# A change to a kernel

A Trainium2 kernel in raw Bass. Each change is traced through the code before it is run; then its result is given, and at the end why.

## The inputs

From the reference program:

~~~python
D_MODEL = 1024
BATCH = 1
SEQ = 512
DEPTH = 1
GRID_W = 64
CTX_LEN = 256
H_RET = 4
RET_DK = 128
RET_DV = 128
RET_W = H_RET * RET_DV
H_GDN = 4
GDN_DK = 128
GDN_DV = 128
GDN_W = H_GDN * GDN_DV
SHORT_CONV = 3
CHUNK = 128
ROPE_BASE = 10000.0
N_STATE = 2 * RET_W + 2 * GDN_W + 4 * H_GDN
N_QUERY = 2 * RET_W + 2 * GDN_W + 2 * D_MODEL
N_IN = N_STATE + N_QUERY
N_EXPERTS = 64
TOP_K = 8
N_GROUPS = 8
TOPK_GROUPS = 4
D_EXPERT = 256
D_SHARED = 256
ROUTED_SCALE = 2.5
EXPERT_BLOCK = 128
EPS = 1e-6
D_MIX = D_MODEL
CONV_CH = D_MIX // 2
CONV_WIDTH = 31
N_HEADS = 8
HEAD_DIM = (D_MIX - CONV_CH) // N_HEADS
ATTN_W = N_HEADS * HEAD_DIM
NA_ROWS = 8
NA_COLS = 16
QB_W = 16
KB_W = 32
N_EXPERTS_2 = 16
D_EXPERT_2 = 2048
EC_FACTOR = 2
N_MOD = 6
NEG_INF = -1e30
W_IN_COLS = 2 * CONV_CH + 3 * ATTN_W
_drawn_inputs = setup_inputs
def setup_inputs(seed=0):
    out = dict(first_inputs(seed))
    for name, value in second_inputs(seed + 1).items():
        if name != "x":
            out[name + "_2"] = value
    return out
def setup_inputs(seed=0):
    import zlib
    import numpy as np
    out = dict(_drawn_inputs(seed))
    spreads = {}
    factors = {'norm_mix_post': 3.65,
     'norm_ffn_post': 5.486,
     'ret_gn_w': 4.362,
     'gdn_norm_w': 4.1,
     'ctx_2': 3.268,
     'b_mod_2': 4.5,
     'norm_mix_g_2': 8.0,
     'conv_b_2': 8.0,
     'conv_ln_g_2': 8.0,
     'conv_ln_b_2': 8.0,
     'rpb_2': 8.0,
     'norm_ffn_g_2': 8.0}
    for name, (base, spread) in spreads.items():
        noise = np.random.default_rng([zlib.crc32(name.encode()), seed]).standard_normal(out[name].shape)
        drawn = base * np.exp(spread * noise) if base else spread * noise
        out[name] = jnp.asarray(drawn.astype(out[name].dtype))
    for name, factor in factors.items():
        out[name] = (out[name] * factor).astype(out[name].dtype)
    return out
~~~

## The kernel

This version passes the check below. Parts that the changes do not touch are left out, as marked.

~~~python
from contextlib import ExitStack
import concourse.bass as bass
import numpy as np
from concourse import mybir
ALU = mybir.AluOpType
ACT = mybir.ActivationFunctionType
F32 = mybir.dt.float32
I32 = mybir.dt.int32
U32 = mybir.dt.uint32
AX = mybir.AxisListType.X
EPS = 1e-6
NX, NC = 4, 2
# ... lines 13 to 51 left out
    cols, at = {}, 0
# ... lines 53 to 78 left out
    def up(self, *step):
        self.n += self.unit
        assert self.total is None or self.n <= self.table[step], (step, self.n)
        if self.total is None:
            self.table[step] = self.n
        return self.sem, self.unit
    def at(self, *step):
        return self.sem, self.table[step] if self.total is not None else 0
    def now(self):
        return self.sem, self.n
# ... lines 89 to 107 left out
        self.arena, self.at, self.hi = arena, lo, hi
# ... lines 109 to 121 left out
class Kernel:
    W = 53100
    def __init__(self, nc, ctx, I, out):
        self.nc, self.I, self.out = nc, I, out
        self.S = Signals(nc, ctx)
        self.arena = ctx.enter_context(nc.sbuf_tensor("arena", [128, self.W], F32))
        self.ps = [ctx.enter_context(nc.psum_tensor(f"b{i}", [128, 512], F32)) for i in range(8)]
        cst = Area(self.arena, 0, self.W)
        self.CT = cst(NCONST)
        self.C = {k: self.CT[:, a:a + n] for k, (a, n) in CCOLS.items()}
        self.ident = self.C["ident"]
        self.C["iota64"] = self.C["iota"][:, 0:64]
        self.X0 = cst.at
        self.X = cst(4096).rearrange("p (t d) -> p t d", t=4)
        self.R0 = cst.at
        self.G1, self.A2, self.S2, self.G2 = cst(1024), cst(1024), cst(1024), cst(1024)
# ... lines 138 to 141 left out
        self.HT = ar(8 * 768).rearrange("p (k n) -> p k n", k=8)
# ... lines 143 to 155 left out
    def tiny(self, n):
        self.small_at += n
        assert self.small_at <= 1024
        return self.small[:, self.small_at - n:self.small_at]
class Norm:
    def __init__(self, K, name, tiles, bufs, trash, ssc, dstT, banks, shared=True):
        self.shared = shared
        self.K, self.name, self.tiles, self.bufs, self.trash = K, name, tiles, bufs, trash
        self.ssc, self.dstT, self.banks = ssc, dstT, banks
        S = K.S
        self.mm, self.dve, self.act, self.pool = S("norm_mm"), S("norm_dve"), S("norm_act"), S("norm_pool")
    def bank(self, i, half):
        return self.K.ps[self.banks[(2 * i + half) % len(self.banks)]]
    def square(self, e, i):
        n, r = self.name, self.ssc[:, i:i + 1]
        e.wait_ge(*self.act.now())
        e.activation(self.trash, self.tiles[i][0], ACT.Square, accum_out=r).then_inc(*self.act.up(n, "sq", i))
        e.wait_ge(*self.act.at(n, "sq", i))
        e.activation(r, r, ACT.Sqrt, bias=self.K.eps, scale=1.0 / 1024).then_inc(*self.act.up(n, "rms", i))
    def scale(self, e, i):
        n, nb, r = self.name, len(self.bufs), self.ssc[:, i:i + 1]
        src, A, _, _ = self.tiles[i]
        e.wait_ge(*self.act.at(n, "rms", i))
        e.reciprocal(r, r).then_inc(*self.dve.up(n, "rms", i))
        e.wait_ge(*self.dve.at(n, "rms", i))
        if i >= nb:
            e.wait_ge(*self.mm.at(n, i - nb, 1))
        e.scalar_tensor_tensor(out=self.bufs[i % nb], in0=src, scalar=r, in1=A, op0=ALU.mult, op1=ALU.mult).then_inc(*self.dve.up(n, "scaled", i))
    def shift(self, e, i):
        n, b = self.name, self.bufs[i % len(self.bufs)]
        e.wait_ge(*self.dve.at(n, "scaled", i))
        e.tensor_tensor(b, b, self.tiles[i][2], ALU.add).then_inc(*(self.pool if self.shared else self.dve).up(n, "row", i))
    def row(self, e, i):
        e.wait_ge(*(self.pool if self.shared else self.dve).at(self.name, "row", i))
    def transpose(self, e, i):
        n, nb, N = self.name, len(self.bufs), len(self.banks)
        self.row(e, i)
        for half in range(2):
            before = 2 * i + half - N
            if before >= 0:
                e.wait_ge(*(self.dve if self.shared and before % 2 else self.act).at(n, *self.last(before % 2), before // 2))
# ... lines 197 to 207 left out
    def out_dve(self, e, i):
        n, col = self.name, self.tiles[i][3]
        e.wait_ge(*self.mm.at(n, i, 1))
        e.tensor_copy(self.dstT[:, 4:8, col:col + 128], heads(self.bank(i, 1)[:, :])).then_inc(*self.dve.up(n, "out", i))
# ... lines 212 to 226 left out
    def shifts(self, e):
        for i in range(len(self.tiles)):
            self.shift(e, i)
# ... lines 230 to 238 left out
class Rows:
    def __init__(self, K, name, rows, gains, banks):
        self.K, self.name, self.rows, self.gains, self.banks = K, name, rows, gains, banks
        S = K.S
        self.mm, self.dve, self.act = S("rows_mm"), S("rows_dve"), S("rows_act")
# ... lines 244 to 262 left out
    def take_dve(self, e, n):
        dst, _, _, gain, plus = self.rows[n]
        if gain is not None:
            for h in range(2):
                cs = slice(h * 512, (h + 1) * 512)
# ... lines 268 to 276 left out
def first_rows(K):
    S, C, I, ps, msb, HT = K.S, K.C, K.I, K.ps, K.msb, K.HT
    rows_at = K.area(K.R0, K.R0 + 4096)
    hb, trash = [rows_at(1024) for _ in range(3)], rows_at(1024)
# ... lines 281 to 287 left out
    mm, dve, act_ = S("first_mm"), S("first_dve"), S("first_act")
    tiles = [K.X[:, i, :] for i in range(4)] + [cx[:, i, :] for i in range(2)]
    K.first = dve
# ... lines 291 to 294 left out
    def sp(e):
        e.dma_start(K.scT[0], I["cT"]).then_inc(*came_c.up())
        e.dma_start(K.X[:, 0:2, :], x_rows[:, 0:2, :]).then_inc(*came_t[0].up("x", 0))
# ... lines 298 to 301 left out
    def act(e):
        e.dma_start(K.X[:, 2:4, :], x_rows[:, 2:4, :]).then_inc(*came_t[1].up("x", 1))
        e.dma_start(cx, I["ctx"].rearrange("(t p) d -> p t d", p=128)).then_inc(*came_t[2].up("x", 2))
        e.dma_start(modcol, I["modcol"]).then_inc(*came_b.up("first"))
# ... lines 306 to 310 left out
        for i in range(6):
# ... lines 312 to 314 left out
            e.activation(trash, tiles[i], ACT.Square, accum_out=r).then_inc(*act_.up("sq", i))
            e.wait_ge(*act_.at("sq", i))
            e.activation(r, r, ACT.Sqrt, bias=K.eps, scale=1.0 / 1024).then_inc(*act_.up("rms", i))
# ... lines 318 to 326 left out
    def out_act(e, i):
        e.wait_ge(*mm.at("T", i, 0))
        e.activation(HT[:, 0:4, i * 128:i * 128 + 128], heads(bank(i, 0)[:, :]), ACT.Copy).then_inc(*act_.up("out", i))
    def out_dve(e, i):
        e.wait_ge(*mm.at("T", i, 1))
        e.tensor_copy(HT[:, 4:8, i * 128:i * 128 + 128], heads(bank(i, 1)[:, :])).then_inc(*dve.up("out", i))
    def dve_(e):
# ... lines 334 to 349 left out
        e.wait_ge(*came_b.at("first"))
# ... lines 351 to 393 left out
def projections(K):
    S, C, I, ps, HT = K.S, K.C, K.I, K.ps, K.HT
    ar = K.area(K.keep1)
    K.FM = FM = ar(12 * 772).rearrange("p (b n) -> p b n", b=12)
    K.RK = RK = ar(3072).rearrange("p (t n) -> p t n", t=6)
    K.RV = RV = ar(3072).rearrange("p (t n) -> p t n", t=6)
    K.RQ = RQ = ar(2048).rearrange("p (t n) -> p t n", t=4)
    GABf = ar(96)
    K.GAB = GABf.rearrange("p (t n) -> p t n", t=6)
    K.keep2 = ar.at
# ... lines 404 to 410 left out
    K.lg, K.alog, K.dtb = lgs[:, 0:8], lgs[:, 8:16], lgs[:, 16:24]
    came_w = [S.dma("win0"), S.dma("win1")]
    came_ab, came_cw, came_lg = S.dma("wab"), S.dma("convw"), S.dma("decays")
    mm, dve, act_, pool_ = S("proj_mm"), S("proj_dve"), S("proj_act"), S("proj_pool")
    K.proj_act, K.proj_dve, K.proj_pool, K.came_lg = act_, dve, pool_, came_lg
    SC = 128.0 ** -0.5
    groups = []
    for ci, (kind, b0) in enumerate((("g", 0), ("v", 4), ("q", 8)), 1):
# ... lines 419 to 439 left out
    def pe(e):
        for i, (kind, ci, dst, where, _) in enumerate(groups):
            if i == 1:
                e.wait_ge(*K.first.at("tokens", 1, 7))
# ... lines 444 to 455 left out
            for k in range(8):
# ... lines 457 to 460 left out
                elif kind in "gvq":
                    f, lo, n = where
                    if i == 0:
                        e.wait_ge(*K.first.at("tokens", 0, k))
# ... lines 465 to 471 left out
    def take_act(e, i):
        e.wait_ge(*mm.at(i))
        e.activation(groups[i][2], ps[i % 8][:, 0:width(i)], ACT.Copy,
                     scale=SC if groups[i][0] == "rk" else 1.0).then_inc(*act_.up("out", i))
# ... lines 476 to 478 left out
    def act(e):
        e.wait_ge(*K.first.at("tokens", 1, 7))
# ... lines 481 to 488 left out
    def dve_(e):
        e.wait_ge(*K.first.at("tokens", 1, 7))
# ... lines 491 to 512 left out
    def pool(e):
        e.wait_ge(*K.first.at("tokens", 1, 7))
# ... lines 515 to 518 left out
    K.wrq, K.came_wrq = wr[0], came_w[0]
    K.rope_k = Rope(K, "k", RK)
    K.rope_q = Rope(K, "q", RQ)
    return pe, dve_, act, pool, sp
class Rope:
    def __init__(self, K, name, M):
        C, S = K.C, K.S
# ... lines 526 to 531 left out
    def dve(self, e):
# ... lines 533 to 537 left out
        e.tensor_tensor(self.t1, u[2], u[1], ALU.subtract).then_inc(*v.up(n, "first"))
# ... lines 539 to 544 left out
class ModRows:
    def __init__(self, K, mring, mres):
        S, I = K.S, K.I
        self.K, self.mring = K, mring
# ... lines 549 to 554 left out
        self.mm, self.dve = S("modrow_mm"), S("modrow_dve")
# ... lines 556 to 597 left out
def by_heads(K):
    S, FM, ps = K.S, K.FM, K.ps
    ar = K.area(K.keep2)
    ar(128), ar(36)
    K.KT = KT = ar(3072).rearrange("p (h n) -> p h n", h=4)
    K.QT = QT = ar(2048).rearrange("p (h n) -> p h n", h=4)
    K.KM = KM = ar(3072).rearrange("p (t n) -> p t n", t=6)
    K.VM = VM = ar(3072).rearrange("p (t n) -> p t n", t=6)
    K.keep3 = ar.at
# ... lines 607 to 609 left out
    SC = 128.0 ** -0.5
    mm, dve, act_, pool_ = S("heads_mm"), S("heads_dve"), S("heads_act"), S("heads_pool")
    K.heads_mm, K.heads_dve, K.heads_act, K.heads_pool = mm, dve, act_, pool_
# ... lines 613 to 653 left out
    def act(e):
        e.wait_ge(*K.proj_dve.end())
        for i in range(len(groups)):
            if i == N_TM:
                for name, r in (("k", rk), ("q", rq)):
                    e.wait_ge(*dve.at("sum", name))
                    e.activation(r, r, ACT.Sqrt, bias=K.eps, scale=1.0).then_inc(*act_.up("sqrt", name))
# ... lines 661 to 664 left out
    def l2(e, name, M, tiles, r):
        n = tiles * 4
        m3 = M.rearrange("p t (h d) -> p (t h) d", h=4)
        e.wait_ge(*pool_.at("sq", name))
        e.tensor_reduce(r, sqs[:, 0:n * 128].rearrange("p (a d) -> p a d", d=128), AX, ALU.add).then_inc(*dve.up("sum", name))
# ... lines 670 to 689 left out
    def pool(e):
        e.wait_ge(*mm.at(N_TM - 1))
        e.wait_ge(*K.proj_act.end())
        for name, M, tiles, last in (("k", KM, 6, 11), ("q", GQ, 4, 15)):
# ... lines 694 to 697 left out
            if name == "q":
                e.wait_ge(*dve.at("sum", "k"))
            e.tensor_tensor(sqs[:, 0:n * 128].rearrange("p (a d) -> p a d", d=128), m3, m3, ALU.mult).then_inc(*pool_.up("sq", name))
# ... lines 701 to 709 left out
def retention(K):
    S, C, ps = K.S, K.C, K.ps
# ... lines 712 to 722 left out
    K.keep4 = ar.at
    ra = K.area(K.R0, K.R0 + 4096)
    K.RO = RO = ra(2048).rearrange("p (t n) -> p t n", t=4)
    K.GO = ra(2048).rearrange("p (t n) -> p t n", t=4)
# ... lines 727 to 729 left out
    K.LA = LA = K.tiny(48).rearrange("p (t n) -> p t n", t=6)
    K.BE = BE = K.tiny(48).rearrange("p (t n) -> p t n", t=6)
# ... lines 732 to 734 left out
    mm, dve, act_, pool_ = S("ret_mm"), S("ret_dve"), S("ret_act"), S("ret_pool")
    K.ret = (mm, dve, act_, pool_)
    orders = ((4, 5, 0, 1, 2, 3), (5, 4, 3, 2, 1, 0))
# ... lines 738 to 740 left out
    bank = {g: ps[i % 7] for i, g in enumerate(groups)}
# ... lines 742 to 785 left out
    def act(e):
        all_of(e, K.heads_mm, K.heads_dve, K.rope_q.v)
        e.wait_ge(*K.came_lg.at())
        for h in range(4):
            e.activation(DT[:, h, :], C["dist"], ACT.Exp, scale=lg[:, h:h + 1]).then_inc(*act_.up("dt", h))
            e.activation(tmpd[:, h, :], C["dist"], ACT.Exp, scale=lg[:, 4 + h:5 + h]).then_inc(*act_.up("tmpd", h))
        for h in range(8):
            e.activation(QD[:, h, :], C["row1" if h < 4 else "row128"], ACT.Exp, scale=lg[:, h:h + 1]).then_inc(*act_.up("qd", h))
        e.wait_ge(*dve.at("kd"))
        e.activation(KD, KD, ACT.Exp).then_inc(*act_.up("kd"))
        e.activation(CD, lg, ACT.Exp, scale=128.0).then_inc(*act_.up("cd"))
# ... lines 797 to 805 left out
        e.activation(w1, w1, ACT.Exp, scale=-1.0).then_inc(*act_.up("exp"))
# ... lines 807 to 815 left out
        e.tensor_tensor(DT, DT, per_col(C["up"], 4), ALU.mult).then_inc(*dve.up("dt", 0))
# ... lines 817 to 885 left out
def delta_rule(K):
    S, C, ps = K.S, K.C, K.ps
# ... lines 888 to 899 left out
    K.gate0 = K.arena[:, K.keep1 + 13824:K.keep1 + 17408], K.arena[:, K.keep4 + 2048:K.keep4 + 2560]
    K.came_gate0 = S.dma("wout0")
    assert K.keep1 + 17408 <= K.keep2
    rows = ModRows(K, mring, mres)
    mm, dve, act_, pool_ = S("gdn_mm"), S("gdn_dve"), S("gdn_act"), S("gdn_pool")
    K.gdn = (mm, dve, act_, pool_)
    K.modrows = rows
# ... lines 907 to 917 left out
    first = {}
# ... lines 919 to 946 left out
    bank = {x: ps[i % 7] for i, x in enumerate(order)}
    before = {x: order[i - 7] for i, x in enumerate(order) if i >= 7}
# ... lines 949 to 985 left out
    def pe_small(e, n, u):
        s, d, t = units[n]
        B = sets[n % 3]
        X, XT, P, BT = B["XX"][:, 0:256], B["XX"][:, 256:512], B["A"][:, 0:256], B["BT"]
# ... lines 990 to 1017 left out
    def pe_large(e, n, u):
        s, d, t = units[n]
        B = sets[n % 3]
# ... lines 1021 to 1076 left out
    def act_small(e, n, kind, lv):
        s, d, t = units[n]
        B = sets[n % 3]
# ... lines 1080 to 1084 left out
        elif lv == 6:
            r = half(d)
            e.wait_ge(*mm.at(n, ("XX", 6)))
            e.activation(heads(XTF[d])[r, :, half(1 - d)], h64(p[r, 0:256]), ACT.Copy, scale=-1.0).then_inc(*act_.up(n, ("XX", 6)))
    def act_large(e, n, ph):
        s, d, t = units[n]
        B = sets[n % 3]
        if ph == 0:
# ... lines 1093 to 1098 left out
            e.activation(B["A"], B["A"], ACT.Exp, scale=-1.0).then_inc(*act_.up(n, "A"))
# ... lines 1100 to 1125 left out
    def dve_small(e, n, ph):
        s, d, t = units[n]
        B = sets[n % 3]
        XX = B["XX"]
# ... lines 1130 to 1154 left out
    def dve_large(e, n, ph):
        s, d, t = units[n]
        B = sets[n % 3]
# ... lines 1158 to 1192 left out
        elif ph == 17:
            if t < 4 and first[t] != n:
                e.wait_ge(*mm.at(n, "O"))
                e.wait_ge(*act_.at(first[t], "O"))
# ... lines 1197 to 1201 left out
                    e.tensor_copy(S_[d], p[:, :]).then_inc(*dve.up(n, "S"))
# ... lines 1203 to 1206 left out
                    e.tensor_tensor(S_[d], S_[d], p[:, :], ALU.add).then_inc(*dve.up(n, "S"))
# ... lines 1208 to 1214 left out
    def pool_small(e, n, ph):
        s, d, t = units[n]
        B = sets[n % 3]
# ... lines 1218 to 1233 left out
    def pool_large(e, n, ph):
        s, d, t = units[n]
        B = sets[n % 3]
# ... lines 1237 to 1253 left out
def mixer_out(K):
    S, C, I, ps, HT, X = K.S, K.C, K.I, K.ps, K.HT, K.X
# ... lines 1256 to 1268 left out
    K.KFc = KFc = RYf[:, 0:1024].rearrange("p (b n) -> p b n", b=4)
    K.VTc = VTc = RYf[:, 1024:2048].rearrange("p (t n) -> p t n", t=2)
    K.A1x, K.S1x = GYf[:, 0:1024], GYf[:, 1024:2048]
    cbufs = [GT[:, i, 1024:2048] for i in range(2)]
    K.ss2 = ss2 = K.tiny(20)
    K.H2T = K.area(K.base1)(4096).rearrange("p (k n) -> p k n", k=8)
    r1, r2, r3 = K.tiny(16), K.tiny(16), K.tiny(16)
    K.ssm = ssm = K.tiny(12)
# ... lines 1277 to 1284 left out
    mm, dve, act_, pool_ = S("out_mm"), S("out_dve"), S("out_act"), S("out_pool")
    K.mix = (mm, dve, act_, pool_)
    K.came_rows = came_rows
# ... lines 1288 to 1298 left out
    K.norm2, K.rows_first2 = norm, rows2
    came_cx, came_gain2, K.came_h2 = S.dma("cx2"), S.dma("gains2"), S.dma("h2rows")
# ... lines 1301 to 1305 left out
    bank = {g: ps[(i + 7) % 8] for i, g in enumerate(groups)}
# ... lines 1307 to 1315 left out
    def sp(e):
        all_of(e, *K.gdn)
        all_of(e, K.modrows.mm, K.modrows.dve)
        for n in range(1, 10):
# ... lines 1320 to 1331 left out
            if n == 4:
                e.wait_ge(*dve.at("sums"))
                e.dma_start(X, I["x"].rearrange("(t p) d -> p t d", p=128)).then_inc(*came_x.up("again"))
# ... lines 1335 to 1338 left out
        e.dma_start(gw2, I["gains_2"][:, 0, :]).then_inc(*came_gain2.up("first"))
# ... lines 1340 to 1422 left out
    def wo(e, t, cs=(0, 1)):
# ... lines 1424 to 1448 left out
    def act(e):
        all_of(e, *K.gdn)
        for n in range(6):
# ... lines 1452 to 1457 left out
            if n == 1:
                e.wait_ge(*dve.at("sums"))
                e.activation(r2, r2, ACT.Sqrt, bias=K.eps, scale=1.0 / 128).then_inc(*act_.up("sqrt", 2))
                e.activation(r3, r3, ACT.Sqrt, bias=K.eps, scale=1.0 / 128).then_inc(*act_.up("sqrt", 3))
# ... lines 1462 to 1473 left out
        for t in range(4):
# ... lines 1475 to 1480 left out
            e.activation(RGf[:, 0:1024], O, ACT.Square, accum_out=ssm[:, t:t + 1]).then_inc(*act_.up("sq", t))
            e.wait_ge(*act_.now())
            e.activation(ssm[:, t:t + 1], ssm[:, t:t + 1], ACT.Sqrt, bias=K.eps, scale=1.0 / 1024).then_inc(*act_.up("rms", t))
# ... lines 1484 to 1511 left out
    def dve_(e):
# ... lines 1513 to 1519 left out
        e.tensor_tensor(q1, RO3, RO3, ALU.mult).then_inc(*dve.up("sq"))
        e.wait_ge(*dve.now())
        e.tensor_reduce(r2, q1, AX, ALU.add).then_inc(*dve.up("sum"))
        e.wait_ge(*pool_.at("sq"))
        e.tensor_reduce(r3, q2, AX, ALU.add).then_inc(*dve.up("sums"))
        e.wait_ge(*act_.at("sqrt", 3))
        e.reciprocal(r2, r2).then_inc(*dve.up("inv", 2))
        e.reciprocal(r3, r3).then_inc(*dve.up("inv", 3))
        e.wait_ge(*dve.at("inv", 2))
        e.tensor_tensor(RO3, RO3, per_row(r2, 16, 128), ALU.mult).then_inc(*dve.up("ry", 0))
# ... lines 1530 to 1540 left out
        for t in range(4):
            for c in range(2):
                for kind, at in (("ro", 0), ("go", 1024)):
                    cs = slice(at + c * 512, at + (c + 1) * 512)
                    e.wait_ge(*mm.at(kind, t, c))
                    e.tensor_tensor(GT[:, t, cs], GT[:, t, cs], bank[kind, t, c][:, :], ALU.mult).then_inc(*dve.up(kind, t, c))
                cs = slice(c * 512, (c + 1) * 512)
# ... lines 1548 to 1558 left out
        for t in range(4):
# ... lines 1560 to 1565 left out
            e.tensor_tensor(X[:, t, :], X[:, t, :], O, ALU.add).then_inc(*dve.up("x", t))
            if t == 0:
                e.wait_ge(*came_gain2.at("first"))
# ... lines 1569 to 1583 left out
    def pool(e):
        all_of(e, *K.gdn)
        e.tensor_tensor(q2, GO3, GO3, ALU.mult).then_inc(*pool_.up("sq"))
# ... lines 1587 to 1604 left out
def experts(K):
    S, C, I, ps = K.S, K.C, K.I, K.ps
# ... lines 1607 to 1615 left out
    K.after_ring = ar.at
# ... lines 1617 to 1622 left out
    Y = [rows(512) for _ in range(4)]
# ... lines 1624 to 1631 left out
    NR, CAPB, D, G1, G2, H, Z = (ar(64) for _ in range(7))
# ... lines 1633 to 1648 left out
    mm, dve, act_, pool_ = S("moe_mm"), S("moe_dve"), S("moe_act"), S("moe_pool")
# ... lines 1650 to 1681 left out
    def sp(e):
# ... lines 1683 to 1690 left out
        for i, y in enumerate(rest):
# ... lines 1692 to 1701 left out
        for n, w in enumerate(order):
# ... lines 1703 to 1708 left out
    def pe(e):
# ... lines 1710 to 1752 left out
        for u in range(2):
            for j in range(2):
                x = e.matmul(ps[7][64 * j:64 * j + 64, u * 160:u * 160 + 160], K.ident[:, 64 * u:64 * u + 64], TB, start=True, stop=True, skip_group_check=True)
        x.then_inc(*mm.up("table2"))
        tokens_T(e, 0)
        for i in range(N + 1):
# ... lines 1759 to 1785 left out
            if i < N:
# ... lines 1787 to 1789 left out
                e.transpose(ps[2 + i % 2][:, 0:128], HD[i % 2], K.ident).then_inc(*mm.up("hidT", i))
# ... lines 1791 to 1796 left out
    def shared_hid(e, n):
# ... lines 1798 to 1800 left out
        for j in range(2):
            x = e.transpose(ps[2][:, hs(j)], HS[n % 2][:, hs(j)], K.ident)
# ... lines 1803 to 1816 left out
    def tokens_T(e, i):
# ... lines 1818 to 1824 left out
        for c in range(4):
            x = e.transpose(p[:, hs(c)], XG[i % 6][:, hs(c)], K.ident)
        x.then_inc(*mm.up("xt", i))
    def act(e):
# ... lines 1829 to 1846 left out
        for i in range(N + 1):
# ... lines 1848 to 1854 left out
            if i > 0:
# ... lines 1856 to 1860 left out
                e.activation(Y[q % 4], ps[4 + q % 2][:, :], ACT.Copy, scale=WS[:, b:b + 1]).then_inc(*act_.up("y", q))
# ... lines 1862 to 1870 left out
        up = XGT[n % 2].rearrange("p c n -> p (c n)")[:, 0:256].rearrange("p (j f) -> p j f", j=2)
# ... lines 1872 to 1939 left out
    def place(e):
# ... lines 1941 to 1946 left out
        e.tensor_scalar(G2[0:64, :], NR[0:64, :], nrc, None, ALU.is_gt).then_inc(*dve.up("G2"))
# ... lines 1948 to 1950 left out
        e.tensor_reduce(rcol, G2[0:64, :], AX, ALU.add).then_inc(*dve.up("rcol"))
# ... lines 1952 to 2012 left out
        e.scalar_tensor_tensor(out=GI.bitcast(I32), in0=ps[7][:, 0:160], scalar=C["below"], in1=E0, op0=ALU.add, op1=ALU.add).then_inc(*dve.up("slots"))
# ... lines 2014 to 2042 left out
    def pool(e):
# ... lines 2044 to 2056 left out
        for i in range(N):
# ... lines 2058 to 2064 left out
            e.indirect_dma_start(K.yd[i % 3], off(GI.bitcast(U32)[:, b:b + 1]), Y[i % 4], None, bounds_check=1023,
# ... lines 2066 to 2070 left out
    pdump, pdump2 = K.tiny(1), K.tiny(1)
    gcol, wcol = K.tiny(1), K.tiny(1)
# ... lines 2073 to 2076 left out
    def more(e):
# ... lines 2078 to 2080 left out
    def ov_sp(e, k):
# ... lines 2082 to 2085 left out
        counts["sp"] = n = more(e)
# ... lines 2087 to 2100 left out
    def ov_first(e):
# ... lines 2102 to 2104 left out
        ov_slots(e, slice(1, 2), slice(65, 66))
# ... lines 2106 to 2108 left out
        e.indirect_dma_start(xr, None, K.h2d2, off(gcol.bitcast(U32)), bounds_check=1023, oob_is_err=False).then_inc(o["xg"], 16)
    def ov_pool(e, last):
        if isinstance(e, Count):
            return
        counts["pool"] = n = more(e)
        with e.Fori(0, n) as i:
            e.wait_ge(o["yc"], i + 1)
            e.tensor_tensor(pdump, C["below"], C["below"], ALU.add)
# ... lines 2117 to 2121 left out
            e.tensor_tensor(pdump2, C["below"], C["below"], ALU.add).then_inc(o["free"], 16)
            ov_slots(e, bass.ds(i + 2, 1), bass.ds(i + 66, 1))
            e.wait_ge(o["idx"], i * 32 + 64)
            e.tensor_tensor(pdump, C["below"], C["below"], ALU.add)
            e.drain()
            ov_rows(e)
    def ov_pe(e):
        if isinstance(e, Count):
            return
        with e.Fori(0, more(e)) as i:
            e.wait_ge(o["xg"], i * 16 + 16)
            for c in range(4):
                x = e.transpose(b_t[:, hs(c)], xr[:, hs(c)], K.ident)
# ... lines 2135 to 2143 left out
            e.transpose(b_ht[:, 0:128], hd, K.ident).then_inc(o["ht"], 1)
# ... lines 2145 to 2150 left out
    def ov_dve(e):
        if isinstance(e, Count):
            return
        with e.Fori(0, more(e)) as i:
# ... lines 2155 to 2161 left out
            e.tensor_scalar(yb, b_dn[:, :], wcol, None, ALU.mult).then_inc(o["yc"], 1)
    def ov_act(e):
        if isinstance(e, Count):
            return
        with e.Fori(0, more(e)) as i:
            e.wait_ge(o["gu"], i + 1)
            e.activation(hd, b_gu[:, 0:128], ACT.Silu).then_inc(o["si"], 1)
    K.moe = (mm, dve, act_, pool_, *yout)
    return pe, dve_, act, pool, sp
def combine(K):
    S, ps, X = K.S, K.ps, K.X
    at = K.area(K.keep1 + 8192)
    late = K.area(K.keep1 + 28672)
    YA, YB = ([at(1024) for _ in range(4)] for _ in range(2))
    YC = [at(1024), at(1024), at(1024), late(1024)]
    trash, trash2 = late(1024), late(1024)
    tile = [K.yd[i].rearrange("(t p h) d -> t p (h d)", t=4, h=2) for i in range(3)]
# ... lines 2179 to 2185 stand in the diff
        for t in range(4):
            for i, Y in enumerate((YA, YB, YC)):
                e.dma_start(Y[t], tile[i][t]).then_inc(*came_y[3 * t + i].up("y", t))
    def begin(e):
# ... lines 2190 to 2203 stand in the diff
            if t > 1:
                norm_x.out_act(e, t - 2)
        square(e, 3)
        norm_x.out_act(e, 2)
        norm_x.out_act(e, 3)
# ... lines 2209 to 2223 stand in the diff
        e.reciprocal(r, r).then_inc(*dve.up("rms", t))
        e.wait_ge(*dve.now())
# ... lines 2226 to 2244 stand in the diff
    ar = K.area(K.keep1 + 2048)
    fm = lambda n: ar(4 * n).rearrange("p (b n) -> p b n", b=4)
    K.QF, K.KF = QF, KF = fm(512), fm(512)
    K.VT = VT = ar(2048).rearrange("p (t n) -> p t n", t=4)
    K.VC, K.CY, K.YCT, K.YAT = VC, CY, YCT, YAT = fm(542), fm(512), fm(512), fm(512)
    ar(128)
    table_at = {6: ar.at, 7: ar.at + 768, 4: K.keep1 + 12536, 5: K.keep1 + 13304}
    ar(1664)
    cw = fm(32)
    mask = ar(768)
    ar(256)
    gain = ar(1024)
    K.keep5 = ar.at
    table_at.update({h: K.keep5 + 8192 + 768 * h for h in range(4)})
    none_at = K.keep5 + 11776
    none = K.arena[:, none_at:none_at + 256]
    whole = lambda h: K.arena[:, table_at[h]:table_at[h] + 768]
# ... lines 2262 to 2265 left out
    K.bias = bias
    K.lnc = lnc = K.tiny(8)
    K.VP = [VT[:, g, :] for g in range(4)] + [gain[:, 0:512], gain[:, 512:1024], K.arena[:, K.keep5 + 11264:K.keep5 + 11776]]
    came_r, came_m = [S.dma(f"rpb{i}") for i in range(4)], S.dma("gnw")
    pairs = K.tiny(7).bitcast(I32)
    came_pairs, kept_v, K.came_vp = S.dma("convw"), S.dma("wrt"), S.dma("xg0")
    wr = [ar(4096), ar(4096), K.area(K.keep1 + 12504)(4096)]
    came_cw, K.came_ln, came_gain = S.dma("convw2"), S.dma("lnr"), S.dma("gains2")
    came_w = [S.dma("win2_0"), S.dma("win2_1"), S.dma("win2_2")]
    mm, dve, act_, pool_ = S("proj2_mm"), S("proj2_dve"), S("proj2_act"), S("proj2_pool")
    K.proj2 = (mm, dve, act_, pool_)
    norm = K.norm3
    K.rows_b2 = rows = Rows(K, "block2b", [(K.G1, 2, "selx", None, 0.0), (K.S2, 3, "selx", None, 0.0), (K.G2, 5, "selx", None, 0.0),
# ... lines 2279 to 2284 left out
    number = {g: i for i, g in enumerate(order)}
    by = lambda i: dve if groups[i][0] == "vc" else act_
    def sp(e):
        for ci in range(5):
            if ci == 2:
                norm.done(e)
                e.wait_ge(*K.comb.at("x", 3))
# ... lines 2292 to 2302 left out
        for t in range(4):
            e.wait_ge(*act_.at("out", number["v", t]))
            e.dma_start(K.vd[t * 128:(t + 1) * 128, :], VT[:, t, :]).then_inc(*kept_v.up("values", t))
        for h in (4, 5):
            e.dma_start(whole(h), I["rpb_2"][h]).then_inc(*came_r[h % 4].up(h))
    def pe(e):
        for i in range(len(groups) - 1):
            kind, ci, where = groups[i]
            if kind == "v" and where < 2:
                norm.transpose(e, where)
            if i == 2:
                norm.transpose(e, 2)
                norm.transpose(e, 3)
                norm.done(e)
            if (kind, where) in (("v", 2), ("v", 3)):
                e.wait_ge(*act_.at("out", 6))
                e.wait_ge(*dve.at("out", 7))
# ... lines 2320 to 2325 stand in the diff
                e.wait_ge(*by(i - 8).at("out", i - 8))
            if 12 <= i < 16:
                rows.done(e)
            part(e, i, range(8))
    def part(e, i, ks):
        kind, ci, where = groups[i]
        p, w = ps[i % 8], wr[place[ci]].rearrange("p (k n) -> p k n", k=8)
        for k in ks:
            if kind == "v":
                x = e.matmul(p[:, :], HT[:, k, hs(where)], w[:, k, :], start=(k == 0), stop=(k == 7))
            else:
                x = e.matmul(p[:, :], w[:, k, hs(where)], HT[:, k, 0:512], start=(k == 0), stop=(k == 7))
        if ks[-1] == 7:
            x.then_inc(*mm.up(i))
    def last_part(e, ks):
        i = len(groups) - 1
        if ks[0] == 0:
            e.wait_ge(*by(i - 8).at("out", i - 8))
        part(e, i, ks)
# ... lines 2345 to 2349 left out
    def out(e, i):
# ... lines 2351 to 2360 left out
        elif kind == "q":
            e.activation(by_groups(QF[:, where, :]), by_rows(p[:, :]), ACT.Copy, scale=-0.125).then_inc(*act_.up("out", i))
# ... lines 2363 to 2415 left out
def attention(K):
# ... lines 2417 to 2423 left out
    HTf = K.HT.rearrange("p k n -> p (k n)")
    PT = [HTf[:, i * 1024:(i + 1) * 1024].rearrange("p (h k n) -> p h k n", h=2, k=4) for i in range(2)]
    trash = YAT[:, 0, :]
    low, z_ = K.tiny(32), K.tiny(32)
    m4, v4 = K.tiny(4), K.tiny(4)
# ... lines 2429 to 2444 left out
    def pe(e):
        K.conv_done(e)
        for t in range(4):
            K.proj2_out(e, "q", t)
            for b in range(4):
                x = e.transpose(ps[4 + t][:, hs(b)], CY[:, b, hs(t)], K.ident)
# ... lines 2451 to 2466 left out
    def scores(e, n):
# ... lines 2468 to 2473 left out
        for i in range(2):
            r = slice(64 * i, 64 * i + 64)
            e.matmul(score(n, i)[:, 0:256], QF[r, c, hs(b)], KF[r, c, at_k:at_k + 256], start=True, stop=False, skip_group_check=True)
        for i in range(2):
            r = slice(64 * i, 64 * i + 64)
            x = e.matmul(score(n, i)[:, 256:512], QF[r, c, hs(b)], KFc[r, c, :], start=False, stop=True, skip_group_check=True)
        x.then_inc(*mm.up("scores", n))
    def spread(e, n):
# ... lines 2482 to 2486 left out
        for i in range(2):
            for k in range(4):
                x = e.transpose(ps[i][:, hs(k)], SB[n % 3][:, i, hs(k)], K.ident)
# ... lines 2490 to 2511 left out
    def back(e):
        e.wait_ge(*dve.at("normed", 3))
        e.wait_ge(*dve.at("low", N - 1, 1))
        for b in range(4):
            for t in range(4):
                x = e.transpose(ps[4 + (b + 1) % 4][:, hs(t)], YM[:, t, hs(b)], K.ident)
            x.then_inc(*mm.up("back", b))
    def act(e):
        for t in range(4):
            e.wait_ge(*mm.at("ym", t))
            e.activation(YM[:, t, :], ps[4 + t][:, :], ACT.Copy, accum_out=m4[:, t:t + 1]).then_inc(*act_.up("ym", t))
        for n in range(N):
            if n == 2:
                K.proj2_out_last(e)
            for i in range(2):
                p = SB[n % 3][:, i, :]
                e.wait_ge(*dve.at("low", n, i))
                e.activation(p, p, ACT.Exp, bias=low[:, 2 * n + i:2 * n + i + 1], scale=-1.0,
                             accum_out=z_[:, 2 * n + i:2 * n + i + 1]).then_inc(*act_.up("exp", n, i))
            if n:
                take(e, n - 1)
            if 2 <= n < 6:
# ... lines 2534 to 2536 left out
                e.activation(trash, YM[:, t, :], ACT.Square, bias=m4[:, t:t + 1], accum_out=v4[:, t:t + 1]).then_inc(*act_.up("sq", t))
            if n == 6:
                e.wait_ge(*act_.at("sq", 3))
                e.activation(v4, v4, ACT.Sqrt, bias=K.eps, scale=1.0 / 512).then_inc(*act_.up("std"))
# ... lines 2541 to 2543 left out
        for b in range(4):
            e.wait_ge(*mm.at("back", b))
            e.activation(YCT[:, b, :], ps[4 + (b + 1) % 4][:, :], ACT.Silu, bias=K.lnc[:, 4 + b:5 + b],
                         scale=K.lnc[:, b:b + 1]).then_inc(*act_.up("yc", b))
# ... lines 2548 to 2553 left out
    def ya(e, c):
        if c == 0:
            e.wait_ge(*act_.at("sq", 3))
# ... lines 2557 to 2579 left out
    def lowest(e, n):
# ... lines 2581 to 2587 left out
        for i in range(2):
# ... lines 2589 to 2591 left out
            e.tensor_tensor_reduce(out=halves(SB[n % 3][:, i, :]), in0=halves(score(n, i)[:, :]), in1=K.bias(h, KINDS[b]),
                                   scale=1.0, scalar=3.0e38, op0=ALU.add, op1=ALU.min,
                                   accum_out=low[:, 2 * n + i:2 * n + i + 1]).then_inc(*dve.up("low", n, i))
# ... lines 2595 to 2608 left out
def mixer_out2(K):
    S, ps, X = K.S, K.ps, K.X
# ... lines 2611 to 2623 left out
    K.norm_f = norm = Norm(K, "ffn2", [(X[:, t, :], K.A2, K.S2, t * 128) for t in range(4)], K.H2, lsc[:, 1024:2048],
                           K.ss2[:, 8:12], H2T, range(4))
# ... lines 2626 to 2628 left out
    def pe(e):
        for i, g in enumerate(groups):
# ... lines 2631 to 2668 left out
    def dve_(e):
        all_of(e, *K.att)
        K.rows_b2.done(e)
        for g in groups:
            _, t, c = g
            cs = slice(c * 512, (c + 1) * 512)
            e.wait_ge(*mm.at(*g))
            e.tensor_tensor(otmp[c], ps[bank(g)][:, :], K.G1[:, cs], ALU.mult).then_inc(*dve.up(*g))
            e.wait_ge(*dve.now())
            e.tensor_tensor(X[:, t, cs], X[:, t, cs], otmp[c], ALU.add).then_inc(*dve.up("x", t, c))
            if c:
                norm.scale(e, t)
                if t:
                    norm.out_dve(e, t - 1)
        norm.out_dve(e, 3)
    def pool(e):
        all_of(e, *K.att)
        norm.shifts(e)
# ... lines 2687 to 2689 left out
def experts2(K):
    S, C, I, ps, X = K.S, K.C, K.I, K.ps, K.X
# ... lines 2692 to 2716 left out
    NR = len(slots)
    m4, v4 = K.tiny(4), K.tiny(4)
    spare = [K.tiny(1), K.tiny(1)]
    AE = SIL[0:16, 0, :]
    ss2 = K.ss2
# ... lines 2722 to 2736 left out
    at = {u: i for i, u in enumerate(pieces)}
    source = {"g": I["w_gate_2"], "u": I["w_up_2"], "d": I["w_down_2"]}
    sums = [ps[4]] * 15 + [ps[0]]
# ... lines 2740 to 2742 left out
    back_to.update({g: ps[free_banks[i % 7]] for i, g in enumerate(late)})
    reused = {g: late[i - 7] for i, g in enumerate(late) if i >= 7}
# ... lines 2745 to 2753 left out
    def sp(e):
        all_of(e, *K.att)
        e.dma_start(K.wrt2, I["w_rt_2"].rearrange("p k n -> p (k n)")).then_inc(*K.came_wr2.up())
        for i, (kind, n, q, *part) in enumerate(pieces):
# ... lines 2758 to 2768 left out
            if part:
                e.dma_start(slots[place][part[0]], weight[:, part[0] * 2048:part[0] * 2048 + 2048]).then_inc(*came[place].up("w", i))
# ... lines 2771 to 2778 left out
        for t in range(4):
            e.wait_ge(*dve.at("final", t))
            e.dma_start(K.out[0, t * 128:(t + 1) * 128, :], X[:, t, :]).then_inc(*sent.up(t))
# ... lines 2782 to 2788 left out
    def pe(e):
        opened(e)
        e.wait_ge(*dve.at("aff"))
        for t in range(4):
            x = e.transpose(ps[5][0:16, hs(t)], AF[:, t, :], K.ident)
        x.then_inc(*mm.up("affT"))
        e.wait_ge(*dve.at("indices"))
        eye = K.ident[0:16, 0:16].rearrange("p (q o) -> p o q", o=2)
        for o in range(2):
            r = slice(64 * o, 64 * o + 64)
            e.matmul(ps[6][r, 0:16], IXf, K.ident[0:16, 0:16], start=True, stop=True, skip_group_check=True)
            e.matmul(ps[6][r, 16:32], TOPV, K.ident[0:16, 0:16], start=True, stop=True, skip_group_check=True)
# ... lines 2801 to 2804 left out
        for n in range(17):
# ... lines 2806 to 2813 left out
            if n < 16:
                for c in range(2):
# ... lines 2816 to 2820 left out
                    for j in range(4):
                        x = e.transpose(ps[5][:, hs(j)], HID[:, c, hs(j)], K.ident)
# ... lines 2823 to 2831 left out
    def tokens_T(e, q):
        e.wait_ge(*came_xg[q % 2].at(q))
        for half in range(2):
            if q:
                e.wait_ge(*dve.at("add", 2 * q - 2, 3, half))
            for j in range(4):
                x = e.transpose(ps[6 + half][:, hs(j)], XG[:, hs(half * 4 + j)], K.ident)
# ... lines 2839 to 2890 left out
    def act(e):
# ... lines 2892 to 2905 left out
        e.activation(spare[1], K.eps, ACT.Sqrt, bias=K.eps, scale=1.0 / 1024).then_inc(*act_.up("table", 1))
        for t in range(4):
            r = ss2[:, 12 + t:13 + t]
            e.wait_ge(*dve.at("add", 15, t, 1))
            e.activation((XG, XSf)[t % 2], X[:, t, :], ACT.Square, accum_out=r).then_inc(*act_.up("sq", t))
            e.wait_ge(*act_.now())
            e.activation(r, r, ACT.Sqrt, bias=K.eps, scale=1.0 / 1024).then_inc(*act_.up("rms", t))
# ... lines 2913 to 2983 left out
    def weighted(e, q):
# ... lines 2985 to 2990 left out
        e.tensor_tensor(Y2[q % 2], sums[q][:, :], G2h, ALU.mult).then_inc(*dve.up("y", q))
    def final(e, t):
# ... lines 2993 to 2997 left out
        e.scalar_tensor_tensor(out=X[:, t, :], in0=X[:, t, :], scalar=r, in1=gfin, op0=ALU.mult, op1=ALU.mult).then_inc(*dve.up("final", t))
    def pool(e):
        opened(e)
        e.wait_ge(*norm.pool.at("ffn2", "row", 3))
        for o in range(2):
            r = slice(64 * o, 64 * o + 64)
            e.tensor_copy(G2h[r, :], K.G2[r, o * 512:(o + 1) * 512]).then_inc(*pool_.up("g2h", o))
# ... lines 3005 to 3043 left out
def layouts(i):
    f = lambda k: np.asarray(i[k])
    A = {"consts": CONSTS}
# ... lines 3047 to 3123 left out
~~~

## The check

Each version is built for the chip and then run in the instruction-level simulator with its race detector on. The run must end, and the outputs must be finite and agree with the reference within bounds. A version can fail by a data race, a semaphore race, a deadlock, NaN or inf, wrong values, a read of memory that it has not written, or a refusal by the build. The simulator fills memory that was never written with NaN and refuses most reads of bytes that still belong to an earlier tile.

## Change 1, to the kernel above

~~~diff
--- before.py
+++ after.py
@@ -2179,7 +2179,9 @@
     ss2 = K.ss2
     came_y = [S.dma(f"ring{i}") for i in range(12)]
     dve, act_ = S("comb_dve"), S("comb_act")
-    norm_x = Norm(K, "mix2x", [(X[:, t, :], K.A1x, K.S1x, t * 128) for t in range(4)], YA, trash2, ss2[:, 0:4], K.HT, range(4, 8))
+    norm_x = Norm(K, "mix2x", [(X[:, t, :], K.A1x, K.S1x, t * 128) for t in range(4)], YA, trash2, ss2[:, 0:4], K.HT, range(4, 8), shared=False)
+    more, idle, mm = K.tiny(4), K.tiny(1), S("comb_mm")
+    sums = lambda t, c: ps[(2 * t + c) % 4]
     K.norm3, K.comb = norm_x, dve
     def sp(e):
         all_of(e, *K.moe)
@@ -2190,14 +2192,30 @@
         e.wait_ge(*came_y[0].at("y", 0))
     def pe(e):
         begin(e)
+        for t in range(1, 4):
+            if t == 3:
+                e.wait_ge(*dve.at("gained", 1, 1))
+                e.wait_ge(*act_.at("sq", 1, 1))
+            for i in range(3):
+                e.wait_ge(*came_y[3 * t + i].at("y", t))
+            for c in range(2):
+                for i, Y in enumerate((YA, YB, YC)):
+                    x = e.matmul(sums(t, c)[:, :], K.ident, Y[t][:, c * 512:(c + 1) * 512], start=(i == 0), stop=(i == 2))
+                x.then_inc(*mm.up("sum", t, c))
     def act(e):
         begin(e)
         for t in range(4):
-            r = ss2[:, 16 + t:17 + t]
-            e.wait_ge(*dve.at("sum", t))
+            r, r2 = ss2[:, 16 + t:17 + t], more[:, t:t + 1]
             e.wait_ge(*act_.now())
-            e.activation(trash, YA[t], ACT.Square, accum_out=r).then_inc(*act_.up("sq", t))
-            e.wait_ge(*act_.now())
+            if t:
+                for c, to in ((0, r), (1, r2)):
+                    e.wait_ge(*mm.at("sum", t, c))
+                    e.activation(trash[:, c * 512:(c + 1) * 512], sums(t, c)[:, :], ACT.Square, accum_out=to).then_inc(*act_.up("sq", t, c))
+                e.wait_ge(*dve.at("squares", t))
+            else:
+                e.wait_ge(*dve.at("sum", t))
+                e.activation(trash, YA[t], ACT.Square, accum_out=r).then_inc(*act_.up("sq", t))
+                e.wait_ge(*act_.now())
             e.activation(r, r, ACT.Sqrt, bias=K.eps, scale=1.0 / 1024).then_inc(*act_.up("rms", t))
             if t:
                 square(e, t - 1)
@@ -2209,15 +2227,23 @@
     def square(e, t):
         e.wait_ge(*dve.at("x", t))
         norm_x.square(e, t)
+    def first(e):
+        e.wait_ge(*came_y[0].at("y", 0))
+        e.wait_ge(*came_y[1].at("y", 0))
+        e.tensor_tensor(YA[0], YA[0], YB[0], ALU.add).then_inc(*dve.up("part"))
+        e.wait_ge(*dve.now())
+        e.wait_ge(*came_y[2].at("y", 0))
+        e.tensor_tensor(YA[0], YA[0], YC[0], ALU.add).then_inc(*dve.up("sum", 0))
+        e.wait_ge(*dve.now())
+        e.tensor_tensor(YB[0], YA[0], K.G2, ALU.mult).then_inc(*dve.up("gained", 0, 1))
     def total(e, t):
-        e.wait_ge(*came_y[3 * t].at("y", t))
-        e.wait_ge(*came_y[3 * t + 1].at("y", t))
-        e.tensor_tensor(YA[t], YA[t], YB[t], ALU.add).then_inc(*dve.up("part", t))
-        e.wait_ge(*dve.now())
-        e.wait_ge(*came_y[3 * t + 2].at("y", t))
-        e.tensor_tensor(YA[t], YA[t], YC[t], ALU.add).then_inc(*dve.up("sum", t))
-        e.wait_ge(*dve.now())
-        e.tensor_tensor(YB[t], YA[t], K.G2, ALU.mult).then_inc(*dve.up("gained", t))
+        for c in range(2):
+            cs = slice(c * 512, (c + 1) * 512)
+            e.wait_ge(*act_.at("sq", t, c))
+            e.tensor_tensor(YB[t][:, cs], sums(t, c)[:, :], K.G2[:, cs], ALU.mult).then_inc(*dve.up("gained", t, c))
+        r = ss2[:, 16 + t:17 + t]
+        e.wait_ge(*act_.at("sq", t, 1))
+        e.tensor_tensor(r, r, more[:, t:t + 1], ALU.add).then_inc(*dve.up("squares", t))
     def residual(e, t):
         r = ss2[:, 16 + t:17 + t]
         e.wait_ge(*act_.at("rms", t))
@@ -2226,19 +2252,18 @@
         e.scalar_tensor_tensor(out=X[:, t, :], in0=YB[t], scalar=r, in1=X[:, t, :], op0=ALU.mult, op1=ALU.add).then_inc(*dve.up("x", t))
     def dve_(e):
         begin(e)
-        for t in range(4):
+        first(e)
+        residual(e, 0)
+        for t in range(1, 4):
             total(e, t)
-            if t:
-                norm_x.scale(e, t - 1)
+            norm_x.scale(e, t - 1)
+            norm_x.shift(e, t - 1)
             residual(e, t)
-            if t > 1:
-                norm_x.out_dve(e, t - 2)
         norm_x.scale(e, 3)
-        norm_x.out_dve(e, 2)
-        norm_x.out_dve(e, 3)
+        norm_x.shift(e, 3)
     def pool(e):
         begin(e)
-        norm_x.shifts(e)
+        e.tensor_tensor(idle, K.C["below"], K.C["below"], ALU.add)
     return pe, dve_, act, pool, sp
 def projections2(K):
     S, I, ps, HT = K.S, K.I, K.ps, K.HT
@@ -2320,6 +2345,8 @@
                 for n in range(2 * where - 4, 2 * where - 2):
                     rows.spread(e, n)
             e.wait_ge(*came_w[place[ci]].at(ci))
+            if i in (0, 2):
+                e.wait_ge(*K.comb.at("gained", 2 + i // 2, 1))
             if kind == "v":
                 norm.out(e, where)
             if i >= 8:
~~~

### Trace

1. Hunks in order.
 - Hunk 1: `norm_x` gets `shared=False`. `more` (4 columns), `idle` (1 column), signal `comb_mm` and `sums`, the map to banks (2t+c)%4, are added.
 - Hunk 2: PE sums YA, YB and YC for t=1..3 by identity matmuls in banks 0..3. ACT squares those banks in two halves into `r` and `r2`.
 - Hunk 3: `first` handles t=0 on DVE. `total` reads PSUM into YB and adds the two square sums in `squares`.
 - Hunk 4: DVE runs `scale` and `shift`, and both `out_dve` uses go. Pool loses `norm_x.shifts` and gets one `idle` add.
 - Hunk 5: PE of projections2 waits for `gained` at i=0 and i=2.

2. Banks and first use. t=1 gives banks 2,3; t=2 gives 0,1; t=3 gives 2,3. `norm_x` uses 4..7. Could a bank still be in use by the experts? `begin` waits for `came_y[0].at("y", 0)`, and that DMA follows `all_of(e, *K.moe)` on sp, so mm, dve and act of the experts have ended. The reuse of 2,3 at t=3 waits for `dve.at("gained", 1, 1)` and `act_.at("sq", 1, 1)`, the last readers of both banks.

3. Are the matmuls legal and right? The stationary operand is `K.ident` [128,128], the moving operand is [128,512] fp32, and the output is 512 fp32, one bank. The Trainium skill's PSUM page says the first matmul of a group clears the written bits of the whole bank, and the later ones accumulate. `start=(i == 0)` opens one group per bank, and a bank holds only one group at a time. The result is YA+YB+YC. For each t, PE waits for all three `came_y[3 * t + i]`, with the full DMA count, before reading. The increment is on the last matmul of each half.

4. PSUM readers. ACT waits for `mm.at("sum", t, c)`; DVE waits for `act_.at("sq", t, c)` before its multiply. Can ACT and DVE meet in one bank? While ACT squares c=1 in the other bank, DVE reads c=0; for one bank DVE is after ACT. At t=2 PE writes 0,1 while ACT and DVE read 2,3. The DVE multiply has one PSUM input and one SBUF input, which is legal.

5. Overwrites of Y. `gained` for (t,0) writes YB[t][:,0:512] while PE may read columns 512..1023 for c=1; these are disjoint. For c=1 the chain sum(t,1) to sq(t,1) to gained(t,1) covers PE's read. `norm_x.scale(e, t)` writes YA[t] later on DVE, after the same chain.

6. Square sums. For t=1: sq(1,0) puts its accumulator in r, sq(1,1) in r2. DVE waits for sq(1,1), a higher count of the same ACT signal, so both have finished, then adds into r and raises squares(1). ACT waits for squares(1) before Sqrt. `trash` halves differ within t; across t `e.wait_ge(*act_.now())` covers the previous write. `more` columns are written by accum_out before DVE reads them. For t=0 the old sequence remains: sum(0), square, wait, Sqrt. `residual` waits for rms t and then `dve.now()`, which includes every `gained` write of YB[t].

7. Progress, first trips. DVE: `first` raises sum 0; ACT squares it, raises rms 0; residual(0) raises x 0. PE has summed 1 and 2 meanwhile. ACT t=1 squares and waits for squares(1); DVE total(1) supplies it. ACT then does `square(e, 0)` (x 0 is there). DVE scale(0), shift(0), residual(1). PE passes sum 3 once gained(1,1) exists, which precedes scale(0).

8. Middle trip. ACT t=2: sq(2,·), squares(2) from total(2), rms 2, square(1), then out_act(0), which needs transpose 0. PE's transpose 0 waits only for shift 0. Then PE waits for gained(2,1), already raised by total(2), and `norm.out(e, 0)`. ACT's out_act(0) provides it. No cycle is seen.

9. Last trip. ACT t=3: sq(3,·) needs sum 3, done; squares(3) comes after residual(2), whose rms 2 is done. out_act(1) needs transpose 1, which PE issues after group 0. square(3) needs x 3; out_act(2) needs transpose 2 at i=2. Its banks 4,5 wait for out 0, and transpose 3 on banks 6,7 waits for out 1. Shift 3 comes after square(3). `norm.done` then needs out 3, which ACT reaches after transpose 3. The order closes; four bufs mean `if i >= nb` never fires.

10. Banks in projections2. Group i uses `ps[i % 8]`. At i=0 the wait is gained(2,1), covering 0 and 1; at i=2 it is `2 + 2 // 2` = 3, gained(3,1), covering 2 and 3. Groups 4..7 come after `norm.done`.

11. `shared=False` inside Norm. `row` and `shift` use dve, and `transpose` waits on act for odd halves with `self.last`. The bodies of `out_act`, `out` and `done` are partly left out; the printed branches show that the flag is carried consistently. A stale `out_dve` wait on this norm is not printed anywhere.

12. Removed ordering. Pool formerly followed scaled(3) through the shifts, and DVE formerly followed every transpose through out_dve(3). Now Pool runs on after `begin`, and DVE after shift 3. Does later work overwrite Y areas? With offsets from keep1, YA is 8192..12288, YB to 16384, YC 0..2 to 19456. VC is 8192..10360, wr[2] 12504..16600, mask 18424..19192. The sp load of ci=2 waits for `norm.done(e)` and `K.comb.at("x", 3)`, and x 3 implies all sums were read. wr[0] and wr[1] are 20472..28664, clear of `late` at 28672. DVE outputs into VC follow a later mm of PE, itself after the transposes.
 Pool's and DVE's own openings in projections2 are in left-out lines, so a write there to VC padding or the mask cannot be judged. Even before, Pool after shift 3 was not ordered after PE's transposes 2 and 3 of YA, so a Pool write into the end of VC that overlaps YA[2] needed a wait of its own.

13. `idle` is written by Pool only and never read; `K.C["below"]` is a constant, and the shape is one column as in `pdump`. The five added tiny columns are small growth; the total cannot be formed.

14. Weighing. No printed line gives a certain fault. The riskiest new access is PE's group 2 write to bank 2 after the t=3 sum, closed by `e.wait_ge(*K.comb.at("gained", 2 + i // 2, 1))`. The remaining risk is a race from the lost Pool or DVE ordering in unseen lines. The forecast is that the version passes.

Verdict before the run: it passes the check (chance of passing: 73 in 100).

### Result

The version passed the check.

## Why change 1 passed

A near version failed with a data race:

~~~text
PsumBankConflict: PSUM bank conflict (core 0): PE WRITE(b0) and the earlier Activation READ(b0) both use PSUM bank 0, partitions 0-31, and nothing orders them: the earlier instruction is Activation instruction #732 and engine PE is only synchronized with Activation instructions through #731.
Prior Instruction I-16108 : ACT Activation wait:S[comb_mm]>=5 out=[dt.float32@arena_set+49673:[[53100, 128], [1, 512]], dt.float32@arena_set+13307:[[53100, 128], [1, 1]]] in=[dt.float32@b0_set:[[512, 128], [1, 512]], 0, 1, 0] func=ActivationFunctionType.Square  update:S[comb_act]++1
[cut]
~~~

From that version to this one:

~~~diff
--- before.py
+++ after.py
@@ -2182,5 +2182,5 @@
     norm_x = Norm(K, "mix2x", [(X[:, t, :], K.A1x, K.S1x, t * 128) for t in range(4)], YA, trash2, ss2[:, 0:4], K.HT, range(4, 8), shared=False)
     more, idle, mm = K.tiny(4), K.tiny(1), S("comb_mm")
-    sums = lambda t, c: ps[(2 * t + 2 + c) % 4]
+    sums = lambda t, c: ps[(2 * t + c) % 4]
     K.norm3, K.comb = norm_x, dve
     def sp(e):
@@ -2346,4 +2346,6 @@
                     rows.spread(e, n)
             e.wait_ge(*came_w[place[ci]].at(ci))
+            if i in (0, 2):
+                e.wait_ge(*K.comb.at("gained", 2 + i // 2, 1))
             if kind == "v":
                 norm.out(e, where)
~~~

The place most likely to break is where PE leaves the sums and starts projections2. There `ps[i % 8]` reuses banks 0 to 3 from group 0 on, while ACT squares those banks and DVE multiplies out of them.

In the near version `(2 * t + 2 + c) % 4` put t=3 in banks 0 and 1, and no wait for the readers of those sums stood before group 0. The message names an Activation Square of b0 waiting for `comb_mm` >= 5. That is the fifth sum, t=3, c=0, in bank 0. PE's write to b0 was ordered only through the Activation instruction before it. The writer is likely group 0's matmul; the printed part of the message names only its engine and the bank.

Now t=2 holds banks 0 and 1, and t=3 holds 2 and 3. At i=0 the wait for `gained`, 2, 1 covers both reads of banks 0 and 1: each DVE multiply first waits for ACT's square of its bank, and DVE runs in order. Group 2 waits for `gained`, 3, 1. It is also behind `norm.transpose(e, 3)`, whose row comes from a DVE shift issued after that multiply.

The rule is the PSUM page's: two engines must be ordered per bank and quadrant. The message enforces it.

The trace in hindsight. The forecast was right. Step 10 decided it, by matching group 0 to banks 0 and 1 and group 2 to banks 2 and 3. One count is off: step 1 says both `out_dve` uses go, while the diff removes three calls, for t - 2, 2 and 3; nothing later rests on it. Step 14 picks group 2 as the riskiest access, but there `norm.transpose(e, 3)` already puts PE behind `gained`, 3, 1; the near run shows the trouble at bank 0. Step 11 rested on left-out bodies of `out_act`, `out` and `done`. Step 12 left Pool's and DVE's openings in projections2 open, and step 9 took the meaning of `norm.done` unseen. The pass settles these doubts for the simulator's check; a chip was not run.

To carry over. When sums move into PSUM banks that the next stage's matmuls reuse, map the last sums to banks and check that PE waits for the last ACT and DVE reader of each bank before its first write there.
